# A change to a kernel

A Trainium2 kernel in Tile. Each change is traced through the code before it is run; then its result is given, and at the end why.

## The inputs

From the reference program:

~~~python
D_MODEL = 1024
BATCH = 1
SEQ = 1024
DEPTH = 1
RET_HEADS = 4
RET_DK = 256
RET_DV = 512
RET_CHUNK = 128
RET_QK_W = RET_HEADS * RET_DK
RET_V_W = RET_HEADS * RET_DV
ATT_GROUPS = ((128, 1), (512, 4), (2048, 16))
N_ATT_GROUPS = len(ATT_GROUPS)
ATT_HEADS_PER_GROUP = 4
ATT_HEAD_DIM = 128
ATT_GROUP_W = ATT_HEADS_PER_GROUP * ATT_HEAD_DIM
N_ATT_HEADS = N_ATT_GROUPS * ATT_HEADS_PER_GROUP
REL_BUCKETS = 32
REL_MAX_DIST = 2048
D_FF = 4 * D_MODEL
N_BRANCHES = 2
RMS_EPS = 1e-6
GN_EPS = 1e-5
ROPE_BASE = 10000.0
IN_SIZES = ([RET_QK_W, RET_QK_W, RET_V_W, RET_V_W]
            + [ATT_GROUP_W] * (3 * N_ATT_GROUPS)
            + [D_MODEL] * N_BRANCHES)
IN_COLS = sum(IN_SIZES)
IN_OFFSETS = [sum(IN_SIZES[:i + 1]) for i in range(len(IN_SIZES) - 1)]
kernel_name = "hybrid_retention_dilated_attn_block"
_drawn_inputs = setup_inputs
def setup_inputs(seed: int = 0) -> dict:
    key = jax.random.key(seed)
    ks = jax.random.split(key, 18)
    nrm = jax.random.normal
    f32 = jnp.float32
    return {
        "x": nrm(ks[0], (BATCH, SEQ, D_MODEL), f32),
        "c": nrm(ks[1], (BATCH, D_MODEL), f32),
        "w_ada": nrm(ks[2], (DEPTH, D_MODEL, 6 * D_MODEL), f32) * D_MODEL ** -0.5,
        "b_ada": nrm(ks[3], (DEPTH, 6 * D_MODEL), f32) * 0.02,
        "norm1_g": 1.0 + 0.02 * nrm(ks[4], (DEPTH, D_MODEL), f32),
        "w_in": nrm(ks[5], (DEPTH, D_MODEL, IN_COLS), f32) * D_MODEL ** -0.5,
        "rel_bias": nrm(ks[6], (REL_BUCKETS, N_ATT_HEADS), f32) * 0.5,
        "ret_gn_g": 1.0 + 0.02 * nrm(ks[7], (DEPTH, RET_V_W), f32),
        "ret_gn_b": 0.02 * nrm(ks[8], (DEPTH, RET_V_W), f32),
        "w_ret_out": nrm(ks[9], (DEPTH, RET_V_W, D_MODEL), f32) * RET_V_W ** -0.5,
        "w_att_out": nrm(ks[10], (DEPTH, ATT_GROUP_W, D_MODEL), f32) * ATT_GROUP_W ** -0.5,
        "w_o": nrm(ks[11], (DEPTH, D_MODEL, D_MODEL), f32) * D_MODEL ** -0.5,
        "norm2_g": 1.0 + 0.02 * nrm(ks[12], (DEPTH, D_MODEL), f32),
        "w_ff1": nrm(ks[13], (DEPTH, D_MODEL, D_FF), f32) * D_MODEL ** -0.5,
        "w_ff2": nrm(ks[14], (DEPTH, D_FF, D_MODEL), f32) * D_FF ** -0.5,
        "norm_f_g": 1.0 + 0.02 * nrm(ks[15], (D_MODEL,), f32),
    }
def setup_inputs(seed=0):
    import zlib
    import numpy as np
    out = dict(_drawn_inputs(seed))
    spreads = {}
    factors = {'norm1_g': 5.291,
     'ret_gn_g': 21.418,
     'ret_gn_b': 21.525,
     'norm2_g': 13.749,
     'norm_f_g': 21.063,
     'rel_bias': 14.762}
    for name, (base, spread) in spreads.items():
        noise = np.random.default_rng([zlib.crc32(name.encode()), seed]).standard_normal(out[name].shape)
        drawn = base * np.exp(spread * noise) if base else spread * noise
        out[name] = __import__('jax').numpy.asarray(drawn.astype(out[name].dtype))
    for name, factor in factors.items():
        out[name] = (out[name] * factor).astype(out[name].dtype)
    return out
~~~

## The kernel

This version passes the check below. Parts that the changes do not touch are left out, as marked.

~~~python
import itertools
import math
from contextlib import ExitStack
import numpy as np
import concourse.bass as bass
import concourse.tile as tile
from concourse import mybir
from concourse._compat import with_exitstack
F32 = mybir.dt.float32
F32R = mybir.dt.float32r
AF = mybir.ActivationFunctionType
ALU = mybir.AluOpType
AX = mybir.AxisListType
P = 128
D = 1024
S = 1024
NK = D // P
H = 4
C = 128
NC = S // C
# ... lines 21 to 61 left out
                raw = self.pool.tile([P, 1024], F32, tag="raw", name=f"raw{i}")
# ... lines 63 to 106 left out
def block_kernel(ctx, tc, io, stop=None, dbg=None):
# ... lines 108 to 113 left out
    wraw = ctx.enter_context(tc.tile_pool(name="wraw", bufs=3))
    whl = ctx.enter_context(tc.tile_pool(name="whl", bufs=3))
    PS = {}
    def banks(single):
# ... lines 118 to 121 left out
        PS["p"] = PS["ctx"].enter_context(tc.tile_pool(name=f"psum{PS['i']}", bufs=2, space=bass.MemoryType.PSUM,
                                                       reuse_waits="tile"))
        PS["n"] = 8 if single else 4
        PS["mm"], PS["first"] = 2, {}
    banks(True)
    def ps_mm(name):
        return PS["first"].pop("mm", None) or PS["p"].tile([P, 2, 512], F32, tag="mm", bufs=PS["mm"], name=name)
    def ps_s(name, shape=(P, 512)):
        return PS["first"].pop("s", None) or PS["p"].tile(list(shape), F32, tag="s", bufs=PS["n"], name=name)
    def ps_ac(name, j):
        tag = f"ac{j % 4}"
        return PS["first"].pop(tag, None) or PS["p"].tile([P, 512], F32, tag=tag, bufs=1, name=name)
    def banks_pv(order):
        banks(False)
        PS["n"], PS["mm"] = 2, 1
        for t in order:
            PS["first"][t] = ps_mm("mmf") if t == "mm" else ps_s("sf") if t == "s" else ps_ac(t + "f", int(t[2]))
    def banks_sc():
        banks(False)
        PS["first"]["s"] = ps_s("sf")
# ... lines 142 to 144 left out
    a1 = cst.tile([P, NK], F32, name="a1")
    a2 = cst.tile([P, NK], F32, name="a2")
    dsh = cst.tile([P, NK // 2], F32, name="dsh")
    pad = cst.tile([P, 2 * NK], F32, name="ng2")
    ng2 = pad[:, :NK]
# ... lines 150 to 163 left out
    def mm3(outs, w, xs, first, last, skip=False):
        wh, wl = w
        for o, (xh, xl) in zip(outs, xs):
            nc.tensor.matmul(o, wl, xh, start=first, stop=False, skip_group_check=skip)
# ... lines 168 to 176 left out
    class Blocks:
# ... lines 178 to 202 left out
        def flush(self):
            if self.low:
                _, _, t, src = self.low
                self.low = None
                nc.vector.tensor_sub(t[:, 512:], src, fv(t[:, :512]))
        def mm(self, q, n, ms=range(4)):
            if self.low and self.low[:2] == (q, n):
                self.flush()
            bank = BANK[n]
            ps = self.ps.setdefault(q, [None] * 4)
            if ps[bank] is None:
                ps[bank] = ps_s(f"{self.name}p{q}{bank}")
            t, kind = self.w[q, n]
            for m in ms:
                mm3([ps[bank]], (t[:, m * P:m * P + P], t[:, 512 + m * P:512 + m * P + P]), [self.x[OPERAND[n], m]],
                    m == 0 and n not in ("12", "s4", "22"), m == 3, True)
            if ms[-1] == 3 and self.kept(kind):
                self.slots.append(kind)
        def post(self, q, n):
            a, d, b, c = self.ps[q]
            if n == "11":
                self.t[q] = self.temps(f"{self.name}t{q}")
                nc.scalar.copy(self.t[q][0], a)
                return
            u, v = self.t[q]
            if n == "s1":
                nc.scalar.copy(v, d)
                self.held.add(q)
            elif n == "s2" and q in self.held:
                nc.vector.tensor_sub(u, u, b)
                nc.vector.tensor_add(v, v, u)
                self.out(q, "22", c, v)
            elif n == "s2":
                nc.vector.tensor_sub(u, u, b)
                nc.vector.tensor_sub(v, c, u)
                self.out(q, "22", v, d)
            elif n == "12":
                self.out(q, "11", a)
            elif n == "22":
                self.out(q, "21", c, u)
            elif n == "s4":
                self.out(q, "12", u, d)
        def run(self, items, sums, before=lambda q, n: None, after=lambda q, n: None, ahead=(), lazy=False):
            items_ahead = lambda i: i + 1 < len(items) and items[i + 1][1] in ahead
            for i, (q, n) in enumerate(items):
                before(q, n)
                self.mm(q, n)
                if n in ahead:
                    self.post(q, n)
                while sums and len(self.slots) > 1:
                    self.prep(sums.pop(0))
                if not items_ahead(i) and not (lazy and sums):
                    self.flush()
                if n not in ahead and n != "s1":
                    self.post(q, n)
                after(q, n)
    r0 = ExitStack()
    right0 = r0.enter_context(tc.tile_pool(name="right0", bufs=1, side="right"))
    cb = right0.tile([P, 1024], F32, name="cb")
    hpool_ctx = ExitStack()
    hpool = hpool_ctx.enter_context(tc.tile_pool(name="hpool", bufs=1))
    hh = [hpool.tile([P, S], F32R, name=f"hh{k}") for k in range(NK)]
    hl = [hpool.tile([P, S], F32R, name=f"hl{k}") for k in range(NK)]
    def halves(h, l):
        return [(h[:, :512], l[:, :512]), (h[:, 512:], l[:, 512:])]
    hx = [halves(hh[k], hl[k]) for k in range(NK)]
    decay = right0.tile([P, H * C], F32, name="decay")
    cs = right0.tile([P, 2, S], F32, name="cossin")
    x_ctx = ExitStack()
    xpool = x_ctx.enter_context(tc.tile_pool(name="xpool", bufs=1, reuse_waits="tile"))
    def x4(name, dt=F32):
        return xpool.tile([P, 1024], dt, tag="x", bufs=26, name=name)
    xt = [x4(f"xt{k}") for k in range(NK)]
    rb1 = x4("rb1")
    onehot = [x4("onehot0"), x4("onehot1")]
    rows = [x4("rows"), onehot[1][:, 384:]]
    brow_d = [dram.tile([12, 384], F32, name=f"browd{g}") for g in range(3)]
    bias_d = [[dram.tile([P, 384], F32, name=f"biasd{g}_{a}") for a in range(4)] for g in range(3)]
    early = {}
    def early_load(k):
# ... lines 283 to 289 stand in the diff
        for b in range(nb):
            nc.tensor.matmul(ss[:, b:b + 1], acc[:, b * P:(b + 1) * P], ones, start=True, stop=True)
        if meanwhile:
            meanwhile()
        return rstd_of(ss[:, :nb], name, pool)
    def rstd_of(ss, name, pool):
        nb = ss.shape[1]
        rs = pool.tile([P, 8], F32, tag="rs", bufs=2, name=name + "rs")
        nc.vector.tensor_scalar(rs[:, :nb], ss, 1.0 / D, RMS_EPS, op0=ALU.mult, op1=ALU.add)
        nc.gpsimd.tensor_tensor(rs[:, :nb], rs[:, :nb], mhalf[:, :nb], op=ALU.pow)
        return rs
    def rstd_bcast(rs, b0, nb, name):
        rb = ps_s(name + "rb")
        for b in range(nb):
            nc.tensor.matmul(rb[:, b * P:(b + 1) * P], rs[:, b0 + b:b0 + b + 1].to_broadcast([P, P]),
                             ident, start=True, stop=True)
        return rb[:, :nb * P]
# ... lines 307 to 313 stand in the diff
    def startup(issue, prepare, limits):
        limits = iter(limits)
        first["release"] = lambda: issue(next(limits))
        crow, orow = x4("crow")[:1], x4("orow")[:1, :P]
# ... lines 318 to 331 stand in the diff
            early_load(k)
            if k in (0, 1, 3):
                issue((k + 3) // 2)
# ... lines 335 to 350 stand in the diff
        mod1(1, (SC1,))
        h1_low(0)
        first["lows"].pop(0)()
        mod1(1, (SH1,))
    def bias_rows(g):
        ps = ps_s(f"pb{g}")[:12, :384]
        nc.tensor.matmul(ps, rel[:33], bias_cut(onehot, g)[:33], start=True, stop=True)
        r = bias_cut(rows, g)[:12]
        nc.scalar.copy(r, ps)
    def bias_out(g):
        for a in range(4):
            src = brow_d[g][4 * g + a:4 * g + a + 1]
            nc.sync.dma_start(bias_d[g][a], src.to_broadcast([P, 384]))
    def mod1(k, parts=(SC1, SH1)):
        for i in parts:
            i += k
            t = early[i]
            nc.vector.scalar_tensor_tensor(t, t, 1.0, cb, op0=ALU.mult, op1=ALU.mult, accum_out=mods[:, i:i + 1])
    def mod_prep(i):
        def prep(raw):
            nc.vector.scalar_tensor_tensor(raw, raw, 1.0, cb, op0=ALU.mult, op1=ALU.mult,
                                           accum_out=mods[:, i:i + 1])
            nc.vector.tensor_add(mods[:, i:i + 1], mods[:, i:i + 1], vec[:, VC_BADA + i:VC_BADA + i + 1])
        return prep
    def mod_load(i):
        return io["w_ada"][i], mod_prep(i)
    def h1_mods(k):
        sh = mods[:, SH1 + k:SH1 + k + 1]
        nc.vector.tensor_add(sh, sh, vec[:, VC_BADA + SH1 + k:VC_BADA + SH1 + k + 1])
        nc.vector.scalar_tensor_tensor(a1[:, k:k + 1], mods[:, SC1 + k:SC1 + k + 1], bs1[:, k:k + 1],
                                       vec[:, VC_N1 + k:VC_N1 + k + 1], op0=ALU.add, op1=ALU.mult)
    def h1_scale(k, j=None):
        ts = slice(0, S) if j is None else slice(512 * j, 512 * j + 512)
        t = xt[k][:, ts]
        nc.vector.scalar_tensor_tensor(t, t, a1[:, k:k + 1], rb1 if j is None else first["rb"][j],
                                       op0=ALU.mult, op1=ALU.mult)
        nc.scalar.activation(hh[k][:, ts], t, AF.Identity, bias=mods[:, SH1 + k:SH1 + k + 1])
    def h1_low(k):
        nc.vector.scalar_tensor_tensor(hl[k], xt[k], mods[:, SH1 + k:SH1 + k + 1], fv(hh[k]),
                                       op0=ALU.add, op1=ALU.subtract)
    def proj_mm(ps, w, ks=range(NK), order=range(NK)):
        outs = ps if isinstance(ps, list) else [ps[:, 0, :], ps[:, 1, :]]
        for i in ks:
            mm3(outs, wk(w, order[i]), hx[order[i]], i == 0, i == NK - 1)
    def proj_gen(ps, w):
        for k in range(NK):
            proj_mm(ps, w, [k])
            yield
    def at(gen, n, call):
        for i, _ in enumerate(gen):
            if i == n:
                call()
            yield
    def drain(gen):
        for _ in gen:
            pass
    def weave(main, n, fill, m, lag=0, rest=True):
        done = 0
        for i, _ in enumerate(main):
            while i >= lag and done * (n - lag) < (i + 1 - lag) * m:
                next(fill, None)
                done += 1
        if rest:
            drain(fill)
    ret_ctx = ExitStack()
    R = {}
    def open_ret():
        x_ctx.close()
        R["p"] = ret_ctx.enter_context(tc.tile_pool(name="ret", bufs=1, reuse_waits="tile"))
        R["j"] = j_tile(2)
        for n in R_SMALL:
            R[n] = r_small(n, "00")
        R["state"] = R["p"].tile([P, 2, DV], F32, name="state")
        R["sh"] = R["p"].tile([P, 2, DV], F32R, name="stateh")
        R["sl"] = R["p"].tile([P, 2, DV], F32R, name="statel")
    R_SMALL = {"sm": ([P, C], F32, 1), "kh": ([P, 2, P], F32R, 1), "kl": ([P, 2, P], F32R, 1), "smh": ([P, C], F32R, 2),
               "sml": ([P, C], F32R, 2)}
    def r_small(n, name):
        if n in R:
            return R.pop(n)
        shape, dt, bufs = R_SMALL[n]
# ... lines 432 to 445 left out
    def copy_block():
        if copies:
            d, src, n, j = copies.pop(0)
            nc.sync.dma_start(d[n][j], io[src][WB[n], j])
            if n == "s3":
                quarter_sums(d, io[src], j)
# ... lines 452 to 474 left out
    NG = H * NC
    qk_d = [dram.tile([P, 4, S], F32, name=f"qkd{h}") for h in range(H)]
    v_d = [dram.tile([P, NC, 2, DV], F32, name=f"vd{h}") for h in range(H)]
    def fetch_qk(i):
        h, c = divmod(i, NC)
# ... lines 480 to 487 left out
    def fetch_v(i):
        h, c = divmod(i, NC)
# ... lines 490 to 508 left out
    def s_kt(i):
        p = R["p"]
        g = i
        h, c = divmod(g, NC)
        t = hd["j", g]
        ps = ps_s(f"sT{h}{c}")
# ... lines 515 to 519 left out
        pk = ps_s(f"kT{h}{c}", (P, 2, P)) if c < NC - 1 else None
# ... lines 521 to 524 left out
    def s_halves(g):
        h, c = divmod(g, NC)
# ... lines 527 to 542 left out
    def on_T(h, c):
        po = ps_s(f"oT{h}{c}", (P, 4, P))
        on = hd["o", h, c]
        if c == 0:
            hd["on", h] = [etile(f"on{h}{e}") for e in range(4)]
# ... lines 548 to 566 left out
    def norm_bias(g):
        h, c = divmod(g, NC)
# ... lines 569 to 572 left out
    def normed(g):
        h, c = divmod(g, NC)
        po, _, gr = hd["o", h, c]
        nb = hd.pop("nb")
        on = R["p"].tile([P, DV], F32, tag="on", bufs=2, name=f"onm{h}{c}")
        nc.scalar.activation(on, po, AF.Identity, scale=gr, bias=nb)
        hd["o", h, c] = on
    def silu(h, e):
        hd["srg", h, e] = etile(f"srg{h}{e}")
        nc.scalar.activation(hd["srg", h, e], flat(hd["rgp"]), AF.Silu)
    def chunk(h, c, ahead, w=None):
        p = R["p"]
        g = NC * h + c
# ... lines 586 to 589 left out
        if g == 2:
            first["release"]()
        if c == 7 and h in (1, 2):
            hd["sums"] = result_sums(slice(2 * h - 2, 2 * h))
# ... lines 594 to 621 left out
        if c < NC - 1:
# ... lines 623 to 629 left out
        elif c < NC - 1:
# ... lines 631 to 638 left out
        po = ps_s(f"o{h}{c}")
# ... lines 640 to 644 left out
        if c < NC - 1:
# ... lines 646 to 652 left out
        if g > 1:
            on_T(*divmod(g - 2, NC))
# ... lines 655 to 666 left out
        if c < NC - 1:
# ... lines 668 to 679 left out
    va_d = [dram.tile([S, 512], F32, name=f"vad{g}") for g in range(3)]
    aq_d = {(p, g, a): dram.tile([P, S], F32, name=f"aqd{p}{g}{a}") for p in range(2) for g in range(3) for a in range(2)}
    h12_d = [dram.tile([P, 2, 512], F32, name=f"h12d{m}") for m in range(4)]
    av = {}
    def av_k(g, k, w):
        ws = slice((k % 2) * 512, (k % 2) * 512 + 512)
        if k == 0:
            av[g] = [ps_s(f"av{g}{c}") for c in range(NC)]
# ... lines 688 to 693 left out
        for group in groups:
            for c in range(NC):
                for x, j in group:
                    nc.tensor.matmul(av[g][c], x[k][:, c * C:(c + 1) * C], w[j][:, ws], start=k == 0 and (x, j) == parts[0],
                                     stop=k == NK - 1 and (x, j) == parts[2], skip_group_check=True)
        for c in range(NC) if k == NK - 1 else ():
            if c % 2 == 0:
                t = x4(f"avo{g}{c}")
# ... lines 702 to 704 left out
    def split_first(raw):
# ... lines 706 to 708 left out
        first["lows"].append(lambda: nc.vector.tensor_sub(lo, raw, fv(hi)))
        return hi, lo
    split_first.weight = True
    def av_first(kk):
        def body(ahead, w):
            for k in (2 * kk, 2 * kk + 1):
                if k == 0:
                    for j, rb in enumerate(first["rb"]):
                        nc.scalar.copy(rb1[:, 512 * j:512 * j + 512], rb)
                if k % 2 == 0:
                    ahead(1)
                if k + 1 < NK:
                    h1_mods(k + 1)
                    h1_scale(k + 1)
                    if first["lows"]:
                        first["lows"].pop(0)()
                        h1_low(k + 1)
                        if k + 2 < NK:
                            mod1(k + 2)
                    elif k + 2 < NK:
# ... lines 729 to 736 left out
                if k == 3:
                    first["release"]()
# ... lines 739 to 750 left out
                if k == NK - 1:
# ... lines 752 to 754 left out
                    sh = mods[:, SH1:SH1 + NK].rearrange("p (m j) -> p m j", j=2)
# ... lines 756 to 763 left out
    def sums_of_h(name):
        low = None
        for m in range(4):
            k = 2 * m + 1
            e, o = xt[2 * m], xt[k]
# ... lines 769 to 782 left out
            if name != "t4":
                t = x4(f"xa{name}{m}", F32R)
# ... lines 785 to 792 left out
    ABW = io["w_av"]
    def avb_tile(n, part, name):
        if n in (2, 4, 6) or n > 11:
            return x4(name, F32R)
        return whl.tile([P, 1024], F32R, tag="w" + part, name=name)
    def avb_load(m):
        AB["w", m] = x4(f"abr{m}")
# ... lines 800 to 813 left out
    def avb_fetch(i, j):
        n = ABSEQ[i]
        raw = AB["w", i, j] = cs[:, j] if n == "s3" else x4(f"abr{n}{j}")
# ... lines 817 to 822 left out
        if j is not None and ABSEQ[m] in ("s1", "s2", "s4"):
# ... lines 824 to 827 left out
        nc.scalar.activation(hi, raw, AF.Copy, scale=sign)
# ... lines 829 to 833 left out
        if j is not None and ABSEQ[m] in ("s1", "s2"):
            avb_sum(j, {"s1": "s2", "s2": "s4"}[ABSEQ[m]])
    def avb_mm(i, m):
# ... lines 837 to 844 left out
        for p in range(4):
            if m == 0 and i > 0:
                avb_post(i - 1, p)
            if new and m == 0:
                AB["ps", bank, p] = ps_s(f"av{bank}{p}")
            xh, xl = (z[:, p * P:p * P + P] for z in XA[x, m])
            mm3([AB["ps", bank, p]], (xh, xl), [(wh, wl)], new and m == 0, m == 3, True)
    def avb_post(i, p):
        n = ABSEQ[i]
        ps = AB["ps", VPLAN[n][2], p]
        if n == "11":
            AB["r", p] = x4(f"abr{p}")
# ... lines 857 to 874 left out
    def av_blocks(ahead):
        def tables():
            nc.sync.dma_start(cs, io["cossin"])
            nc.sync.dma_start(decay, io["decay"])
# ... lines 879 to 909 left out
    def a_load(q, part):
        pair = PAIRS[q]
        src = io[{"g": "w_gate2", "a": "w_aq", "s": "w_rg2"}.get(pair[0]) or f"w_r{pair[1]}"]
        i = 2 * pair[1] + pair[2] if pair[0] == "a" else pair[-1]
        if q == 0 or q % 2 == 0 and part == 2:
            r = x4(f"wa{q}{part}")
        else:
            r = wraw.tile([P, 1024], F32, tag="raw", name=f"wa{q}{part}")
        nc.sync.dma_start(r, src[2 * i + part - 1])
        BA.raw[q, part] = r
    def a_place(kind, name):
        return x4(name, F32R) if kind == "x" else whl.tile([P, 1024], F32R, tag=kind, name=name)
    def a_two(name):
        t = x4(name)
# ... lines 924 to 927 left out
    def a_out(q, n, x, y=None):
        pair = PAIRS[q]
        if q not in OA:
            OA[q] = [x4(f"qa{q}{i}") for i in range(2)]
# ... lines 932 to 939 left out
        f = {"g": AF.Sigmoid, "s": AF.Silu}.get(pair[0], AF.Copy)
# ... lines 941 to 956 left out
    def rotate(q):
        _, t, h = PAIRS[q]
        u, v = BA.t[q]
        for hf in range(2):
            hs = slice(512 * hf, 512 * hf + 512)
# ... lines 962 to 969 left out
    srg_d = [[dram.tile([P, S], F32, name=f"srgd{h}{i}") for i in range(2)] for h in range(H)]
    gate_d = [dram.tile([P, S], F32, name=f"gated{i}") for i in range(16)]
    BA = Blocks("qa", XA, ["x"] * 4 + ["wh", "wl"] * 3, lambda kind: True, a_place, a_two, a_temps, a_out)
    def queries_keys(ahead):
# ... lines 974 to 979 left out
        def before(q, n):
            if n == ORDER[0] and q + 2 < NA:
                for part in (1, 2):
                    a_load(q + 2, part)
# ... lines 984 to 1015 left out
    def v_place(i, part, j):
        name = f"vw{part}{i}{j}"
        return whl.tile([P, 1024], F32R, tag="w" + part, name=name) if i % 3 == 1 and i < 13 else x4(name, F32R)
# ... lines 1019 to 1034 left out
    def v_mm(i, p):
# ... lines 1036 to 1038 left out
        if new:
            V["ps", bank, p] = ps_s(f"v{bank}{hp}{p}")
# ... lines 1041 to 1044 left out
    def v_post(i, p):
        hp, n = VSEQ[i]
        ps = V["ps", VPLAN[n][2], p]
        if n == "11":
            V["r", p] = x4(f"vr{hp}{p}", F32R)
# ... lines 1050 to 1057 left out
        if n != "s4" and i > len(VSEQ) - 4:
            t = x4(f"vo{i}{p}", F32R).rearrange("p (a b) -> p a b", a=2)
        elif n != "s4":
            t = wraw.tile([P, 2, DV], F32R, tag="raw", name=f"vo{i}{p}")
# ... lines 1062 to 1071 left out
    later_mods = [G1 + k for k in range(NK)] + [SH2 + k for k in range(NK)] + \
                 [SC2 + k for k in range(NK)] + [G2 + k for k in range(NK)]
    def later_mod(b, j):
        t = cs[:, b]
        nc.vector.scalar_tensor_tensor(t, t, 1.0, cb, op0=ALU.mult, op1=ALU.mult, accum_out=mods[:, j:j + 1])
        nc.vector.tensor_add(mods[:, j:j + 1], mods[:, j:j + 1], vec[:, VC_BADA + j:VC_BADA + j + 1])
    MODS = {"next": 0}
    def mod_fetch(i):
        if i < len(later_mods):
            nc.sync.dma_start(cs[:, i % 2], io["w_ada"][later_mods[i]])
# ... lines 1082 to 1086 left out
    def values(ahead):
        last = len(VSEQ) - 1
        for i, (hp, n) in enumerate(VSEQ):
            if i + 2 <= last:
                v_load(i + 2)
            for p in range(4):
# ... lines 1093 to 1108 left out
                if i == last - 2 and p == 3:
                    first["release"]()
# ... lines 1111 to 1125 left out
    for kk in range(4):
        steps.add(av_first(kk), [(io["w_av"][kk], split_first)], manual=True)
# ... lines 1128 to 1130 left out
    r_loads = {(0, 0): [io["w_rg"][0]], (H - 1, 7): [io["w_ak"][4]]}
    for t in range(1, 2 * H):
        r_loads[(t // 2, 2) if t % 2 else (t // 2 - 1, 7)] = [io["w_rg"][t]]
    for h in range(H):
        for c in range(NC):
# ... lines 1136 to 1139 left out
    A = {"later": []}
# ... lines 1141 to 1157 left out
    def tok(g, blk):
        return slice(128 * blk, 128 * blk + 128)
    def keys(g, blk):
        if g == 0 and blk > 0 or g == 1 and blk % 2 == 1:
            return slice(128 * (blk - 1), 128 * (blk + 1))
# ... lines 1163 to 1216 left out
    def scores_gen(pair, g, a):
# ... lines 1218 to 1221 left out
        for bank in SB[g]:
            ps = ps_s(f"sc{pair}{g}{a}{bank[0]}")
# ... lines 1224 to 1250 left out
    def scores_end(pair, g, a):
# ... lines 1252 to 1264 left out
        for blk in range(8):
            v = pslice(g, t, blk)[0]
            nc.scalar.activation(v, v, AF.Exp, bias=ng[:, blk:blk + 1], accum_out=st[:, g, blk, 2 + a:3 + a])
# ... lines 1268 to 1276 left out
    def v_fetch(pair, g):
        for j in range(2):
            if g == 0:
                A["v", g, j] = [A["r1"].tile([P, S], F32R, tag="att", bufs=8, name=f"vl{pair}{g}{j}")]
# ... lines 1281 to 1284 left out
    def vs_high(pair, g, j):
        if g == 0:
            hi = A["r1"].tile([P, S], F32R, tag="att", bufs=8, name=f"vh{pair}{g}{j}")
# ... lines 1288 to 1311 left out
    def stats_out(pair, g):
        if g == 1:
            A["stn"] = A["p"].tile([P, 3, 8, 4], F32, tag="stn", name=f"stn{pair}")
        d = dram.tile([S, 4], F32, name=f"std{pair}{g}")
# ... lines 1316 to 1320 left out
    def weights(pair):
# ... lines 1322 to 1343 left out
        ds = [dram.tile([S, 2], F32, name=f"wtd{pair}{g}") for g in (1, 2)]
# ... lines 1345 to 1363 left out
    def pv_tr(pair, g, a, bank):
        p, t = A["p"], A["P", g, a]
        pt = ps_s(f"pt{pair}{g}{a}{bank[0]}")
# ... lines 1367 to 1374 left out
    def pv_mm(pair, g, a, bank, pt, accs):
# ... lines 1376 to 1382 left out
        for i, q, k, n in runs:
            cs = slice(i * 128, (i + n) * 128)
            hf = q // 4
            first = hf not in accs
            if first:
# ... lines 1388 to 1390 left out
            nc.tensor.matmul(o, v[1], ph[:, cs], start=first, stop=False, skip_group_check=True)
            nc.tensor.matmul(o, v[0], pl[:, cs], start=False, stop=False, skip_group_check=True)
            nc.tensor.matmul(o, v[0], ph[:, cs], start=False, stop=True, skip_group_check=True)
    def pv_end(pair, g, a, acc, hf):
        sumt = A["P", 0, a][:, :1024]
        if g == 0:
            nc.scalar.copy(sumt[:, 512 * hf:512 * hf + 512], acc)
        else:
            n = 2 * g
            sv = sumt.rearrange("p (i r) -> p r i", r=2 * n)[:, n * hf:n * hf + n]
            nc.vector.tensor_add(sv, acc.rearrange("p (r i) -> p r i", r=n), sv)
        if g == 2 and hf == 1:
            h = 2 * pair + a
            ah = A["r1"].tile([P, S], F32R, tag="att", bufs=8, name=f"ah{h}")
            al = A["r1"].tile([P, S], F32R, tag="att", bufs=8, name=f"al{h}")
# ... lines 1406 to 1430 left out
    def weave_pv(main, n, pair, parts, ahead, last=None):
        first = A.get(("at", pair), 0)
        if first == 0:
# ... lines 1434 to 1437 left out
        A["at", pair] = first + parts
        lead = 2 if first == 0 else 1
        done = 0
        for y in range(parts):
# ... lines 1442 to 1445 left out
            for call in calls.get(first + y, ()):
                call()
        drain(main)
        if first + parts == NPV:
# ... lines 1450 to 1466 left out
    def att_step(pair, i):
        g, a = combos[i]
        def body(*args):
# ... lines 1470 to 1473 left out
            if i > 0:
                last = combos[i - 1]
                weave(gen, NK, scores_gen(pair, *last), len(SB[last[0]]), lag=2)
            elif pair == 0:
# ... lines 1478 to 1480 left out
                on_T(H - 1, NC - 2)
                on_T(H - 1, NC - 1)
                drain(gen)
                u_final(H - 1)
                for add in result_sums(slice(4, 8)):
# ... lines 1486 to 1488 left out
            else:
                weave_pv(gen, NK, 0, 10, args[0], lambda: k_split(pair, g, a, ps))
# ... lines 1491 to 1503 left out
    def cover_step(pair, n):
        i = COVER[pair][n]
        def body(*args):
# ... lines 1507 to 1529 left out
            else:
                weave_pv(gen, NK, pair, 20 if pair else (16, 14)[n - 2], args[0])
                t = A["r1"].tile([P, S], F32, tag="att", bufs=8, name=f"g0{i}s")
# ... lines 1533 to 1535 left out
    for pair in range(2):
        for i, (g, a) in enumerate(combos):
            steps.add(att_step(pair, i),
                      ([] if i == pair == 0 else [wsplit(io["w_ak"][g * 4 + 2 * pair + a])]) +
                      ([(aq_d[pair, *combos[i - 1]], q_prep(pair, *combos[i - 1]))] if i > 0 else []),
                      manual=i == 0)
        for n in range(len(COVER[pair])):
            more = [(aq_d[pair, *combos[-1]], q_prep(pair, *combos[-1]))] if n == 0 else []
            steps.add(cover_step(pair, n), more + [wsplit(io["w_gate"][len(COVER[0]) * pair + n])], manual=n > 0)
# ... lines 1545 to 1547 left out
    def gate_step(ahead, w):
        ps = ps_mm("gate9")
        weave_pv(proj_gen(ps, w), NK, 1, 20, ahead)
# ... lines 1551 to 1553 left out
        t = G["p"].tile([P, S], F32, tag="g1", bufs=8, name="g11")
# ... lines 1555 to 1559 left out
    def gate_load(b, j):
        G[b, j] = G["p"].tile([P, S], F32, tag=f"g{b}", bufs=8, name=f"g{b}{j}")
        nc.sync.dma_start(G[b, j], gate_d[8 * b + j])
    steps.add(gate_step, [wsplit(io["w_gate"][len(COVER[0] + COVER[1])])], manual=True)
    def open_mh():
        hpool_ctx.close()
        G["mh"] = mh_ctx.enter_context(tc.tile_pool(name="mh", bufs=1, reuse_waits="tile"))
        nc.vector.scalar_tensor_tensor(a2, mods[:, SC2:SC2 + NK], 1.0, vec[:, VC_N2:VC_N2 + NK],
                                       op0=ALU.add, op1=ALU.mult)
        G["mp"] = mh_ctx.enter_context(tc.tile_pool(name="mp", bufs=1, reuse_waits="tile"))
        sh = mods[:, SH2:SH2 + NK].rearrange("p (m j) -> p m j", j=2)
# ... lines 1571 to 1638 left out
    def r_place(i, part, s):
        name = f"rw{part}{i}{s}"
        if i == 0:
            return G["p"].tile([P, 1024], F32R, tag="g0", bufs=8, name=name)
        if i % 3 == 1:
            return whl.tile([P, 1024], F32R, tag="w" + part, name=name)
# ... lines 1645 to 1650 left out
    def r_mm(i, p):
# ... lines 1652 to 1654 left out
        if new and bank != "c":
            Q["ps", bank, p] = ps_s(f"ro{bank}{p}")
        hi, lo = Q["w", i, p // 2]
        for m in range(4):
            k = slice(512 * (p % 2) + m * P, 512 * (p % 2) + m * P + P)
            mm3([Q["ps", bank, p]], (hi[:, k], lo[:, k]), [Q["x", i, m]], new and m == 0, m == 3, True)
    def r_post(n, p):
        ps = Q["ps", RPLAN[n][2], p]
        if n == "11":
            Q["r", 2 * p] = G["p"].tile([P, S], F32, tag="g0", bufs=8, name=f"ret{2 * p}")
        if n == "s1":
            Q["r", 2 * p + 1] = G["p"].tile([P, S], F32, tag="g0", bufs=8, name=f"ret{2 * p + 1}")
# ... lines 1667 to 1683 left out
    def r_final(blk, p):
        i, hf = 2 * p + int(blk[0]) - 1, int(blk[1]) - 1
        hs = slice(512 * hf, 512 * hf + 512)
# ... lines 1687 to 1694 left out
    def r_split(blk, p):
        i, hf = 2 * p + int(blk[0]) - 1, int(blk[1]) - 1
        m = G[1, i][:, 512 * hf:512 * hf + 512]
        if blk == "21":
            t = A["r1"].tile([P, S], F32R, tag="att", bufs=8, name=f"m{i}{hf}")
# ... lines 1700 to 1706 left out
    def ret_out(ahead):
        banks(True)
        for p in range(4):
            Q["ps", "c", p] = ps_s(f"roc{p}")
# ... lines 1711 to 1746 left out
    for j in range(4):
        steps.add(att_out_step(j), [wsplit(io["w_att_out"][j])])
    steps.add(ret_out, manual=True)
    def x1_load(f, src=None):
        t = G["p"].tile([P, S], F32, tag="g0", bufs=8, name=f"x1{'r' if src else ''}_{f}")
        nc.sync.dma_start(t, (src or io["xT"])[f])
        G["x1", f] = t
    def norm_acc(x, f, key, pool):
        n = x.shape[1]
        if f == 0:
            acc = pool.tile([P, 512], F32, tag="nacc", bufs=2, name=f"acc{key}")[:, :n]
            nc.scalar.activation(acc, x, AF.Square)
            G["acc", key] = acc
        else:
            sq = pool.tile([P, 512], F32, tag="nsq", bufs=2, name=f"sq{key}{f}")[:, :n]
            nc.scalar.activation(sq, x, AF.Square)
            (nc.vector if f == 7 else nc.gpsimd).tensor_add(G["acc", key], G["acc", key], sq)
    def wo_step(hf, f):
        def body(w):
# ... lines 1766 to 1774 left out
            hs = slice(512 * hf, 512 * hf + 512)
            ps = ps_s(f"wo{hf}{f}")
# ... lines 1777 to 1779 left out
            if hf == 1 and f == 0:
                G["rs"] = rstd_rows(G["acc", "n20"], "n20", G["mp"])
            if hf == 1 and f == 1:
                G["rb"] = rstd_bcast(G["rs"], 0, 4, "n20")
# ... lines 1784 to 1790 left out
    x1_d = [dram.tile([P, S], F32, name=f"x1d{f}") for f in range(8)]
# ... lines 1792 to 1795 left out
    def h2_first(ks):
# ... lines 1797 to 1799 left out
        for k in ks:
            t = G["x1", k][:, :512]
            nc.vector.scalar_tensor_tensor(t, t, a2[:, k:k + 1], G["rb"], op0=ALU.mult, op1=ALU.mult)
# ... lines 1803 to 1808 left out
        if ks[-1] == NK - 1:
            low()
    for hf in range(2):
        for f in range(8):
            steps.add(wo_step(hf, f), [wsplit(io["w_o"][f])])
# ... lines 1814 to 1817 left out
    a_d = {t: dram.tile([P, S], F32, name=f"ad{t}") for t in range(8 * NS, 2 * NQ)}
    xs_d = [dram.tile([P, 7, 4, 512], F32, name=f"xsd{c}") for c in range(NS)]
    def w1_load(q, part):
        if q < 2:
            t = G["p"].tile([P, 1024], F32, tag="g1", bufs=8, name=f"w1r{q}{part}")
        elif q < 3:
            t = wraw.tile([P, 1024], F32, tag="raw", name=f"w1r{q}{part}")
        else:
            t = G["p"].tile([P, 1024], F32, tag="g0", bufs=8, name=f"w1r{q}{part}")
        nc.sync.dma_start(t, io["w_ff1"][2 * q + part - 1])
        BF.raw[q, part] = t
# ... lines 1829 to 1839 left out
    def f_out(q, n, x, y=None):
        if ("out", q) not in M:
            M["out", q] = [G["p"].tile([P, S], F32, tag="g0", bufs=8, name=f"a{2 * q + i}") for i in range(2)]
# ... lines 1843 to 1849 left out
        nc.scalar.activation(o, o, AF.Square)
# ... lines 1851 to 1859 left out
    def a_sums(q, part):
        e, o = M["out", q]
        r = A["r1"].tile([P, 2, 512], F32, tag="att", bufs=8, name=f"as{q}{part}")
        if part == 0:
# ... lines 1864 to 1871 left out
        nc.sync.dma_start(xs_d[c][:, 3 + 2 * part:5 + 2 * part, m], r)
    BF = Blocks("f", X, ["g1"] * 4 + ["att*"] * 4 + ["att"] * 2 + ["att*"] * 2 + ["wh", "wl"] * 3,
                lambda kind: kind in ("att", "wh", "wl"), f_place, f_sums, f_temps, f_out)
    def x_split(name, m, src, pool, tag, bufs, k=None):
# ... lines 1876 to 1887 left out
    def ff1(ahead):
        def t_(k, half):
            return G["x1", k][:, 512 * half:512 * half + 512]
        def norm(k):
            t = t_(k, 1)
            nc.vector.scalar_tensor_tensor(t, t, a2[:, k:k + 1], G["rb"], op0=ALU.mult, op1=ALU.mult)
        BF.mm(0, "11", range(3))
        G["rs"] = rstd_rows(G["acc", "n21"], "n21", G["mp"], lambda: BF.prep((2, "11"), (2, "s1")))
# ... lines 1896 to 1898 left out
        G["rb"] = rstd_bcast(G["rs"], 0, 4, "n21")
# ... lines 1900 to 1964 left out
        for k in range(NK):
            del G["x1", k]
        for part in (1, 2):
            w1_load(3, part)
        sums = [(q, n) for q in range(2, NQ) for n in ORDER]
        items = sums[:4] + [(0, "22"), (1, "22")] + sums[4:]
        def before(q, n):
            if (q, n) == (2, "22"):
                for part in (1, 2):
                    w1_load(4, part)
            if q > 2 and n == ORDER[0] and q + 2 < NQ:
                for part in (1, 2):
                    w1_load(q + 2, part)
# ... lines 1978 to 1980 left out
        late = {(q + 1, n): (q, part) for q in range(Q0, Q0 + 4 * NS) for part, n in enumerate(("11", "s1"))}
# ... lines 1982 to 2001 left out
    def b_tiles(name):
        return (G["p"].tile([P, S], F32R, tag="g1", bufs=8, name=name + "h"),
                A["r1"].tile([P, S], F32R, tag="att", bufs=8, name=name + "l"))
    def b_raw(c, b, s):
# ... lines 2006 to 2008 left out
        nc.sync.dma_start(t, io["w_ff2s"][(4 * c + ("11", "12", "21", "22").index(b)) * 2 + s])
# ... lines 2010 to 2018 left out
    def b_load(i):
        for j in range(2):
# ... lines 2021 to 2025 left out
            lo = A["r1"].tile([P, S], F32R, tag="att", bufs=8, name=f"b{i}{j}l")
            nc.sync.dma_start(fv(lo), src)
            B["x", i, j] = lo
    def b_x(i, j):
        lo = B["x", i, j]
        hi = G["p"].tile([P, S], F32R, tag="g1", bufs=8, name=f"b{i}{j}h")
# ... lines 2032 to 2053 left out
    def b_mm(i, p):
        c, n = SEQ[i]
        bank = PLAN[n][1]
        if n in ("11", "s1", "12"):
            B["ps", bank, p] = ps_s(f"f2{bank}{i}{p}")
# ... lines 2059 to 2068 left out
    def second_ahead(n):
        if n == "11":
            nc.vector.tensor_scalar_mul(ng2, mods[:, G2:G2 + NK], -1.0)
# ... lines 2072 to 2090 left out
    def ff2_blocks(ahead):
        for i, (c, n) in enumerate(SEQ):
# ... lines 2093 to 2101 left out
            if i == len(SEQ) - 2:
                first["release"]()
# ... lines 2104 to 2124 left out
    def ff2(c, j):
        def body(w):
            xs = [halves(*M["a", 4 * c + k]) for k in range(4)]
            for f in range(2):
                i = 2 * j + f
                ps = [ps_s(f"f2{c}{i}{hf}") for hf in range(2)]
# ... lines 2131 to 2146 left out
    def ff2_last(r, j):
        t0, n = RUNS[r]
        hs = slice(t0, t0 + n)
        def body():
            for i in (2 * j, 2 * j + 1):
                ps = ps_s(f"f2l{r}{i}")[:, :n]
# ... lines 2153 to 2175 left out
    def fin_rows(r):
        G["rs", r] = rstd_rows(G["acc", f"nf{r}"], f"nf{r}", G["mp"])
    def fin_bcast(r):
        G["rb", r] = rstd_bcast(G["rs", r], 0, RUNS[r][1] // P, f"nf{r}")
    def fin_out(r, tiles):
        t0, n = RUNS[r]
        hs = slice(t0, t0 + n)
        for i in tiles:
# ... lines 2184 to 2186 left out
            nc.vector.scalar_tensor_tensor(o[:, i % 2, :], G["x1", i][:, hs], vec[:, VC_NF + i:VC_NF + i + 1],
                                           G["rb", r], op0=ALU.mult, op1=ALU.mult)
            if i % 2 == 1:
                nc.sync.dma_start(io["out"][i - 1:i + 1].rearrange("f p t -> p f t")[:, :, hs], o)
# ... lines 2191 to 2201 left out
    for c in range(2 * NS, 7):
        for j in range(4):
            steps.add(ff2(c, j), [wsplit(io["w_ff2"][4 * (c - 2 * NS) + j])] + behind)
            behind = [(a_d[4 * c + 4 + j], a_prep(4 * c + 4 + j))]
    for r in range(3):
        for j in range(4):
            steps.add(ff2_last(r, j), behind + [(io["w_ff2"][28 - 8 * NS + j], last_prep(j))] if r == 0 else [])
            behind = []
    steps.run(startup)
    mh_ctx.close()
    gate_ctx.close()
    right_ctx.close()
    PS["ctx"].close()
def _cols(w):
    k, n = w.shape
    return np.ascontiguousarray(w.reshape(k // P, P, n // P, P).transpose(2, 1, 0, 3)).reshape(n // P, P, -1)
def _pairs(w):
    k, n = w.shape
    t = w.reshape(k // 256, 2, P, n // 256, 2, P).transpose(3, 4, 2, 1, 0, 5)
    return np.ascontiguousarray(t).reshape(n // P, P, -1)
def _k4(w):
    k = w.shape[0]
    t = w.reshape(k // 512, 4, P, 4, 2, P).transpose(0, 3, 2, 4, 1, 5)
    return np.ascontiguousarray(t).reshape(k // 512 * 4, P, 1024)
def _quads(w):
    k = w.shape[0]
    t = w.reshape(k // 1024, 4, 2, P, 2, 2, 2, P).transpose(0, 6, 2, 4, 3, 5, 1, 7)
    return np.ascontiguousarray(t).reshape(-1, P, 1024)
def _blocks(w):
    t = _quads(w).reshape(2, 4, 2, P, 1024).transpose(1, 3, 0, 2, 4)
    return np.ascontiguousarray(t.reshape(4, P, 4, 1024).transpose(0, 2, 1, 3))
def _vblocks(w):
    t = w.reshape(4, 2, P, 2, 2, 512).transpose(4, 1, 2, 3, 0, 5)
    return np.ascontiguousarray(t.reshape(4, P, 4, 1024).transpose(0, 2, 1, 3))
def _vcols(w, width):
    n = w.shape[1] // width
    kk = 1024 // width
    t = w.reshape(NK // kk, kk, P, n, width).transpose(3, 0, 2, 1, 4)
    return np.ascontiguousarray(t).reshape(n * (NK // kk), P, 1024)
def _vec(v):
    return np.asarray(v).reshape(-1, P).T
def _constants():
    f = np.float32
    half = 128
    inv = (f(10000.0) ** (-np.arange(half, dtype=f) / f(half))).astype(f)
    ang = inv[:, None] * np.arange(S, dtype=f)[None, :]
    cossin = np.stack([np.cos(ang), np.sin(ang)], axis=1).astype(f)
    cst = np.zeros((P, CS_W), f)
    decay = np.zeros((P, H * C), f)
    cst[:, CS_ID:CS_ID + P] = np.eye(P, dtype=f)
    i = np.arange(C, dtype=np.float64)
    for h in range(H):
        lg = math.log(GAMMA[h])
        decay[:, h * C:(h + 1) * C] = \
            np.where(i[None, :] >= i[:, None], np.exp(-lg * (i[:, None] + 1)), 0.0) / 16.0
        cst[:, CS_KDEC + h] = np.exp(lg * (C - 1 - i)) / 16.0
        cst[:, CS_EPS + h] = GN_EPS * np.exp(-2 * lg * (i + 1))
    cst[:, CS_ONE] = 1.0
    cst[:, CS_MH:CS_MH + 8] = -0.5
    def bucket(d):
        large = 16 + (np.log(np.maximum(d, 1).astype(f) / f(16)) / f(math.log(2048 / 16)) * f(16)).astype(np.int32)
        return np.where(d < 16, d, np.minimum(large, 31))
    onehot = np.zeros((33, 3, 384), f)
    y = np.arange(384)
    m = 255 - y
    for g, (win, dil) in enumerate(GROUPS):
        if g < 2:
            ok, dist = (m >= 0) & (m <= 128), np.clip(m, 0, 128) * dil
        else:
            ok, dist = (m >= 0) & (m <= 127) & (m % 2 == 0), np.clip(m, 0, 127) // 2 * dil
        onehot[bucket(dist), g, y] = 1.0
        onehot[32, g, ~ok] = NEG
    return {"cossin": cossin, "cst": cst, "decay": decay, "onehot": onehot.reshape(33, -1)}
def pack(x, c, w_ada, b_ada, norm1_g, w_in, rel_bias, ret_gn_g, ret_gn_b,
         w_ret_out, w_att_out, w_o, norm2_g, w_ff1, w_ff2, norm_f_g):
    A = np.asarray
    w = A(w_in)[0]
    att = w[:, 6144:10752].reshape(1024, 3, 3, 512)
    rg = w[:, 4096:6144].reshape(1024, 4, 512)
    gates = lambda js: np.concatenate([w[:, 10752 + P * j:10752 + P * j + P] for j in js], axis=1)
# ... lines 2282 to 2288 stand in the diff
             _vec(A(ret_gn_g)[0]), _vec(A(ret_gn_b)[0])], axis=1)),
        "rel_bias": A(rel_bias),
        "w_rq": _pairs(w[:, 0:1024]),
        "w_rk": _pairs(w[:, 1024:2048]),
        "w_rv": _vblocks(w[:, 2048:4096]),
        "w_rg": _cols(rg[:, :, :256].reshape(1024, 1024)),
        "w_rg2": _pairs(rg[:, :, 256:].reshape(1024, 1024)),
        "w_aq": _pairs(att[:, :, 0].reshape(1024, 1536)),
        "w_ak": _cols(att[:, :, 1].reshape(1024, 1536)),
        "w_av": _vcols(att[:, :, 2].reshape(1024, 1536), 512),
        "w_gate": _cols(gates(i for c in COVER for i in c)),
        "w_gate2": _pairs(gates(GATES)),
        "w_ret_out": _blocks(A(w_ret_out)[0]),
        "w_att_out": _k4(A(w_att_out)[0]),
        "w_o": _cols(A(w_o)[0]),
        "w_ff1": _pairs(A(w_ff1)[0]),
        "w_ff2": _k4(np.concatenate([A(w_ff2)[0, :512], A(w_ff2)[0, 3584:]])),
        "w_ff2s": _quads(A(w_ff2)[0, 512:3584]),
    }
    a.update(_constants())
    return a
def kernel(**inputs):
    import concourse.bacc as _bacc
    from concourse.bass_utils import run_bass_kernel_spmd as _run
    packed = pack(**inputs)
    nc = _bacc.Bacc("TRN2", target_bir_lowering=False, num_devices=1, dynamic_dma_scratch_size=1024)
    arrays, io = {}, {}
    for name, a in packed.items():
        arrays[f"in_{name}_dram"] = a
        io[name] = nc.dram_tensor(f"in_{name}_dram", a.shape, mybir.dt.from_np(a.dtype), kind="ExternalInput").ap()
    io["out"] = nc.dram_tensor("out_0_dram", (NK, P, S), F32, kind="ExternalOutput").ap()
    with tile.TileContext(nc) as tc:
        block_kernel(tc, io)
    r = _run(nc, [arrays], core_ids=[0])
    out = r.results[0]["out_0_dram"].reshape(D, S)
    return np.ascontiguousarray(out.T).reshape(1, S, D)
~~~

## The check

Each version is built for the chip and then run in the instruction-level simulator with its race detector on. The run must end, and the outputs must be finite and agree with the reference within bounds. A version can fail by a data race, a semaphore race, a deadlock, NaN or inf, wrong values, a read of memory that it has not written, or a refusal by the build. The simulator fills memory that was never written with NaN and refuses most reads of bytes that still belong to an earlier tile. Tile gives a tile its slot at its first write; tiles of one tag take their slots in the order in which the code first writes them, while other ready work may be reordered; a deadlock over slots is found when the kernel is built. The race detector takes semaphore waits and drains, with what follows from them, as order. Queue order serves between TensorE's matmuls and transposes, except in the row-tile case below; on another engine it does not order a compute instruction's write after an earlier compute instruction's read, whatever the distance. It also counts as data races, when nothing orders them, two engines on one PSUM bank and 32-partition quadrant, reads included; two matmuls from different row tiles of one tiling mode into one bank and quadrant; and two Pool instructions in which different Q7 cores both read or both write the same 16 partitions, the cores being counted from each operand's start partition. A wait on an engine's compute instruction covers its earlier compute instructions. Most reads of SBUF or PSUM bytes last written under another tensor's name are refused, padding included.

## Change 1, to the kernel above

~~~diff
--- before.py
+++ after.py
@@ -283,7 +283,6 @@
         for i in (SC1 + k, SH1 + k):
             early[i] = x4(f"em{i}")
             nc.sync.dma_start(early[i], io["w_ada"][i])
-        nc.sync.dma_start(xt[k], io["xT"][k])
     def rstd_rows(acc, name, pool, meanwhile=None):
         nb = acc.shape[1] // P
         ss = ps_s(name + "ss")
@@ -307,7 +306,6 @@
     bs1 = xpool.tile([P, NK], F32, name="bs1")
     rel = xpool.tile([P, 12], F32, name="rel")
     dsh1 = xpool.tile([P, NK // 2], F32, name="dsh1")
-    ss1 = xpool.tile([P, NK], F32, name="ss1")
     first = {"lows": []}
     def bias_cut(t, g):
         return t[0][:, 384 * g:384 * g + 384] if g < 2 else t[1][:, :384]
@@ -318,14 +316,13 @@
         nc.vector.memset(rel[32:33], 1.0)
         nc.vector.memset(orow, 1.0)
         nc.sync.dma_start(crow, io["c"])
-        xn = [x4(f"xn{b}") for b in range(NC)]
-        for b in range(NC):
-            nc.sync.dma_start(xn[b], io["x"][b])
-            if b == 1:
+        for k in range(NK):
+            nc.sync.dma_start(xt[k], io["xT"][k])
+            if k == 4:
                 nc.sync.dma_start(rel[:32], io["rel_bias"])
                 for g in range(3):
                     nc.sync.dma_start(bias_cut(onehot, g)[:33], io["onehot"][:, 384 * g:384 * g + 384])
-            if b == 4:
+            if k == 6:
                 nc.sync.dma_start(ct, io["cst"])
                 nc.sync.dma_start(vec, io["vec"])
         for k in range(NK):
@@ -335,16 +332,26 @@
         for j in range(2):
             pc = ps_s(f"pc{j}")
             nc.tensor.matmul(pc, orow, crow[:, j * 512:(j + 1) * 512], start=True, stop=True)
-            nc.scalar.activation(cb[:, j * 512:(j + 1) * 512], pc, AF.Silu)
-        for b in range(NC):
-            nc.scalar.activation(xn[b], xn[b], AF.Square, accum_out=ss1[:, b:b + 1])
-        for g in range(3):
+            first["pc", j] = pc
+        acc = x4("acc1")
+        nc.scalar.activation(acc, xt[0], AF.Square)
+        for k in range(1, NK):
+            sq = x4(f"sq{k}")
+            cut = 512 if k == NK - 1 else S
+            for a in range(0, S, cut):
+                part = slice(a, a + cut)
+                nc.scalar.activation(sq[:, part], xt[k][:, part], AF.Square)
+                nc.vector.tensor_add(acc[:, part], acc[:, part], sq[:, part])
+            if k in (2, 3):
+                nc.scalar.activation(cb[:, (k - 2) * 512:(k - 1) * 512], first["pc", k - 2], AF.Silu)
+        for g in range(2):
             bias_rows(g)
-        rs = rstd_of(ss1, "n1", xpool)
+        rs = [rstd_rows(acc[:, 512 * j:512 * j + 512], f"n1{j}", xpool) for j in range(2)]
+        bias_rows(2)
         mod1(0)
         nc.vector.tensor_scalar_add(bs1, vec[:, VC_BADA + SC1:VC_BADA + SC1 + NK], 1.0)
         h1_mods(0)
-        first["rb"] = [rstd_bcast(rs, 4 * j, 4, f"n1{j}") for j in range(2)]
+        first["rb"] = [rstd_bcast(rs[j], 0, 4, f"n1{j}") for j in range(2)]
         prepare(1)
         for j in range(2):
             h1_scale(0, j)
@@ -2282,7 +2289,6 @@
     a = {
         "xT": np.ascontiguousarray(A(x)[0].T).reshape(NK, P, S),
         "c": A(c).reshape(1, D),
-        "x": A(x)[0].reshape(NC, P, D),
         "w_ada": np.ascontiguousarray(A(w_ada)[0].T).reshape(48, P, D),
         "vec": np.ascontiguousarray(np.concatenate(
             [_vec(A(norm1_g)[0]), _vec(A(norm2_g)[0]), _vec(A(norm_f_g)), _vec(A(b_ada)[0]),
~~~

### Trace

1. The diff, hunk by hunk.
- Hunk 1: `early_load` loses the DMA into `xt[k]`; it keeps two `em` loads of tag "x" per call.
- Hunk 2: the tile `ss1` of `xpool` is removed.
- Hunk 3: the eight `xn` tiles go; the first loop loads `xt[k]`; `rel`, `onehot` load at k = 4, `ct`, `vec` at k = 6.
- Hunk 4: both `pc` banks (tag "s", 8 slots) are kept until Silu at k = 2, 3. New tag "x" tiles `acc1`, `sq1` to `sq7`; two `rstd_rows` calls, each with one "s" tile and one "rs" tile (bufs=2); `rstd_bcast` reads `rs[j]` from column 0.
- Hunk 5: `pack` drops the input "x".

2. Removed names. `io["x"]`, `xn` and `ss1` had their printed uses inside the removed lines only. `x1_load` reads `io["xT"]`, which stays in `pack`. `xt[k]` is still loaded once, for k = 0 to 7, now earlier, and before `Square` reads it.

3. Values. `xt[k]` is [128 features of block k, 1024 tokens]. `acc` is written whole by `activation(acc, xt[0], AF.Square)`. For k = 1 to 6, `cut` = 1024 and one part covers all columns. For k = 7, `cut` = 512 gives a = 0 and 512, both halves. So `acc[p, t]` is the sum over eight blocks of x squared. `rstd_rows` with `nb` = 512 // 128 = 4 computes `acc[:, bP:(b+1)P].T @ ones`, a sum over 128 partitions for 128 tokens, into `ss[:, b]`. That totals 1024 features and is scaled by `1.0 / D`. `rs[j][:, b]` holds tokens 512j + 128b onward, which were columns 4j + b of the old `rs`. `rstd_bcast(rs[j], 0, 4)` reads columns 0 to 3, the ones written by `rs[:, :nb]`; columns 4 to 7 stay unread. The arithmetic matches in fp32.

4. PSUM flags. Four `start=True, stop=True` matmuls share the `ss` bank at columns 0 to 3. The Trainium skill, PSUM — Partial Sum Buffer, states that a first matmul clears the written-bits of the bank and not its data. Nothing accumulates here, so columns written earlier survive.

5. PSUM slots of tag "s", `bufs` 8 after `banks(True)`. First writes in code order: `pc0`, `pc1`, `pb0`, `pb1`, `n10ss`, `n11ss`, `pb2`, `n10rb`, `n11rb`. That is nine tiles for eight slots, so `n11rb` needs one release. `pc0` is freed by the Silu at k = 2, whose data dependency is the `pc0` matmul alone. Later the eight `av` banks need all slots, including both `rb`; those are freed by the copy into `rb1` at k == 0 of `av_first`, which is unchanged. Each `ss` bank is written by TensorE and read by VectorE as a tracked dependency on one tile.

6. Tag "rs", bufs=2: `n10rs` and `n11rs` take both slots in `xpool`. The other printed callers pass `G["mp"]`. Two tiles fit two slots.

7. Tag "x", 26 slots, the old code. First writes in order: `orow`, `crow` (2), `xn0`, `xn1` (2), `onehot0`, `onehot1` (2), `xn2`-`xn7` (6): 12. Then `early_load` for eight k writes `em`, `em`, `xt[k]`: 24 more, 36 in all. `xn`, `crow` and `orow` (10 tiles) are freed by work that needs no later slot. That leaves 2 + 24 = 26 held. Is `rows` then a 27th? `bias_rows(0)` writes `rows` after all of these in code order. `onehot0` is read by the matmuls of g = 0 and 1; `pb0` and `pb1` have their own banks, so both matmuls run without `rows`, and `onehot0` is freed. `rows` takes that slot. The count of 26 agrees with `bufs=26`, with no margin, provided the second loop runs `early_load(k)` for all of `range(NK)`, as printed.

8. Tag "x", the new code. First writes in order: `orow`, `crow` (2), `xt0`-`xt4` (7), `onehot0`, `onehot1` (9), `xt5`-`xt7` (12), sixteen `em` tiles (28). Two releases are needed for `em` number 15 and 16. `orow` and `crow` are freed after the two `pc` matmuls, which need no "x" slot. Then 8 `xt` + 2 `onehot` + 16 `em` = 26 are held. `issue(...)` may add tiles in lines left out; that could only raise the count.

9. `acc1` is the next first write of the tag and needs a slot. Which tiles can release without it?
- `onehot0`: read by `bias_rows(0)` and `(1)` matmuls, which need `rel`, `onehot` and banks `pb0`, `pb1`. The banks are free, so `onehot0` releases. The copies into `rows` must come after `acc1` and all `sq`, since `rows` is first written later in the code.
- `onehot1`: it is also `rows[1]` (`onehot[1][:, 384:]`), written by `bias_rows(2)` and read afterwards. `pb2` is first written after `n10ss` and `n11ss` in tag "s", and those need the finished `acc`. It stays held.
- `xt[k]`: read by `h1_scale`, which needs `rb`, which needs `acc`. Held.
- `em` tiles: freed by `mod1(k)`, which needs `cb` and the tile only.
So `acc1` gets the slot of `onehot0`, and `sq1` depends on an `em` release.

10. Can `mod1` run ahead? Step 9 leaves this open. `cb` comes from the Silu calls, placed in the code after `sq2` and `sq3`, but their data dependency is `pc` only, and `cb` lies in `right0`, outside tag "x". Ready work may be reordered, so ScalarE can take both Silu calls while `sq1` has no slot. Then `mod1(0)` is ready: it reads `early[SC1]`, `early[SH1]` and `cb`, works in place, and writes columns of `mods` through `accum_out`. No other printed line reads `early[i]`. The allocation of `mods` is in lines left out. With `mod1(0)` scheduled two slots free, and `mod1(1, ...)` and `mod1(k + 2)` can free more in the same way. `sq1` takes one, and each `sq` is released by its `tensor_add`, so `sq2` to `sq7` rotate through one slot. `rows` follows. The suspected cycle through `sq1` is broken by `mod1(0)`, whose inputs need no new slot.

11. Ordering of new accesses. `sq` goes ScalarE write, VectorE read; `acc` goes ScalarE write, VectorE read-modify-write, TensorE read. All are tile dependencies. Slot reuse under `reuse_waits="tile"` waits for the earlier tile's readers, and each `sq` part is written under its own name before it is read. `h1_scale` overwrites `xt[k]` on VectorE after ScalarE's `Square` read; it reads `rb`, which descends from that read through `acc`. Both `tensor_add` inputs start at partition 0. The two Pool `pow` calls cover 128 partitions from 0, so each core keeps its own 16. `ones` and `mhalf` are defined in lines left out; `ct` is loaded at k == 6, before these reads in code order.

12. Weighing. Values, PSUM slots and operands close. The riskiest new access is the first write of `sq1`, at a point where all 26 "x" slots are held in plain code order. It is closed by `mod1(0)`, which releases two `em` tiles once the reordered Silu calls fill `cb`; extra "x" tiles from `issue` in unprinted lines would tighten this. The forecast is a pass, with a build-time slot deadlock as the remaining risk.

Verdict before the run: it passes the check (chance of passing: 66 in 100).

### Result

The version deadlocked.

~~~text
DeadlockException: Deadlock detected!
Tile raw3_549 (needed by I-550, InstDMACopy from kernel.py::64) is waiting for a slot of tag 'raw' of pool 'wraw' (bufs=3); all of that tag's slots are held by raw0_291, raw1_297, raw2_307.
Tile sq1_331 (needed by I-332, InstActivation from kernel.py::343) is waiting for a slot of tag 'x' of pool 'xpool' (bufs=26); all of that tag's slots are held by acc1_329, em0_289, em10_299, em11_303, em12_309, em13_313, em14_317, em15_321, em1_295, em2_301, em3_305, em4_311, em5_315, em6_319, em7_323, em8_287, em9_293, onehot1_117, xt0_107, xt1_108, xt2_109, xt3_110, xt4_111, xt5_112, xt6_113, xt7_114.
If the tiles on a line above must be live at the same time, raise bufs= for their tag or give some of them another tag.
  line 2326, in kernel: with tile.TileContext(nc) as tc:
~~~

## Trying a fix

All 26 "x" slots stay held: `acc1`, sixteen `em` tiles, `onehot1`, `xt0` to `xt7`. `sq1` waits for a 27th. The first tiles that can end are `em0` and `em8`, through `mod1(0)`, which needs `cb`. Change 1 puts the `Silu` calls behind `sq2` and `sq3` on ScalarE, and the `sq` additions before `mod1(0)` on VectorE. The message shows that the reordering assumed in step 10 did not release them. `raw3`, behind `raw0`, `raw1` and `raw2`, is likely a consequence: their preparation follows in the code. A repair must write `cb` and run `mod1(0)` before the sum begins. Moving only the `Silu` calls would leave `mod1(0)` behind additions that need `sq1`; raising `bufs` costs 4 KiB per partition for each slot.

~~~diff
--- before.py
+++ after.py
@@ -333,5 +333,6 @@
             pc = ps_s(f"pc{j}")
             nc.tensor.matmul(pc, orow, crow[:, j * 512:(j + 1) * 512], start=True, stop=True)
-            first["pc", j] = pc
+            nc.scalar.activation(cb[:, j * 512:(j + 1) * 512], pc, AF.Silu)
+        mod1(0)
         acc = x4("acc1")
         nc.scalar.activation(acc, xt[0], AF.Square)
@@ -343,11 +344,8 @@
                 nc.scalar.activation(sq[:, part], xt[k][:, part], AF.Square)
                 nc.vector.tensor_add(acc[:, part], acc[:, part], sq[:, part])
-            if k in (2, 3):
-                nc.scalar.activation(cb[:, (k - 2) * 512:(k - 1) * 512], first["pc", k - 2], AF.Silu)
         for g in range(2):
             bias_rows(g)
         rs = [rstd_rows(acc[:, 512 * j:512 * j + 512], f"n1{j}", xpool) for j in range(2)]
         bias_rows(2)
-        mod1(0)
         nc.vector.tensor_scalar_add(bs1, vec[:, VC_BADA + SC1:VC_BADA + SC1 + NK], 1.0)
         h1_mods(0)
~~~

`mod1(0)` now needs only loaded tiles and `cb`, so `em0` and `em8` end before the sum. `acc1` and `sq1` fit in code order even before `onehot0` is released; later squares reuse slots after each addition, then `rows` follows. After the sum, `acc1` ends too, leaving the count of the passing version. The values do not change. The main risk is an unprinted "x" allocation in `prepare` or a fault hidden behind this deadlock. Chance of passing: 82 in 100.

The patched version passed the check.

The pass confirms that the slot cycle ends once both Silu calls and `mod1(0)` stand before the squares; the patched version was not run on a chip. The patch cures the fault and keeps the sum over `xt`. It gives up the later Silu placement and puts the additions behind `mod1(0)` and its two `em` loads. The two moves were not tested apart, so "A repair must write `cb` and run `mod1(0)` before the sum begins" says more than the run shows. No other printed place needs mending.

## Why change 1 failed

Tiles that must be live together need as many slots, a rule the message itself gives; a full tag needs a release that can be scheduled without the next new tile. The release need not come first in code order: `acc1` was placed after `onehot0` ended, though the last printed reader of `onehot0`, a matmul of `bias_rows(1)`, stands later in the code on another engine. For `sq1`, the calls that would end `em0` and `em8` stood behind the blocked Square on ScalarE and behind additions that wait for it on VectorE. Before the change, the Silu calls followed the `pc` matmuls directly and each `xn` was squared in place, so the sum of squares asked for no further tile.

On a chip. The build stops while the instructions are being ordered, so no program exists and nothing reaches a chip.

On a chip. The build stops while the instructions are being ordered, so no program exists and nothing reaches a chip.

The trace in hindsight. Step 10 went wrong: "Ready work may be reordered, so ScalarE can take both Silu calls while `sq1` has no slot." It took a reordering for granted, and stacked two of them: Silu ahead of the blocked Square into `sq1`, then `mod1(0)` ahead of `nc.vector.tensor_add(acc[:, part], acc[:, part], sq[:, part])`.

Steps 8 and 9 had the count right: 26 held once `acc1` is placed. The printed code showed that the readers that would end those tiles come after `sq1` in code order, and that the change had moved the writes of `cb` behind it. Step 12 named `sq1` as the riskiest write and then closed it on the unproven reordering; the forecast should have followed the count.

To carry over. When a change adds tiles to a pool tag that is already full, list the holders at each new first write and find one whose last reader, with all that it depends on, can run without the new tile. Where every release depends on later instructions being moved ahead of the blocked write, or of work that waits for it, on the same engine, treat the slot deadlock as open.
